# A change to a kernel

A Trainium2 kernel in raw Bass. Each change is traced through the code before it is run; then its result is given, and at the end why.

## The inputs

From the reference program:

~~~python
D_MODEL = 1024
BATCH = 1
SEQ = 256
DEPTH = 1
GRID_W = 64
CTX_LEN = 256
HEAD_DIM = 64
N_Q_HEADS = 8
N_KV_HEADS = 2
Q_PER_KV = N_Q_HEADS // N_KV_HEADS
ATTN_WIDTH = N_Q_HEADS * HEAD_DIM
KV_WIDTH = N_KV_HEADS * HEAD_DIM
WINDOW = 128
BLOCK = 128
ROPE_BASE = 10000.0
ROPE_PAIRS = HEAD_DIM // 4
CONV_WIDTH = D_MODEL // 2
CONV_K = 3
PEER_HEADS = 8
PEER_KEY_DIM = 256
PEER_N_KEYS = 128
PEER_N_EXPERTS = PEER_N_KEYS * PEER_N_KEYS
PEER_TOPK = 16
PEER_CHUNK = 128
N_MOD = 6
EPS = 1e-6
NEG_INF = -1e30
PROJ_SIZES = (ATTN_WIDTH, KV_WIDTH, KV_WIDTH, CONV_WIDTH, CONV_WIDTH, CONV_WIDTH, D_MODEL, D_MODEL)
PROJ_WIDTH = sum(PROJ_SIZES)
PROJ_SPLITS = tuple(int(s) for s in np.cumsum(PROJ_SIZES)[:-1])
KV_START = ATTN_WIDTH
KV_END = ATTN_WIDTH + 2 * KV_WIDTH
DEPTH_2 = 2
N_HEADS = 16
N_KV_HEADS_2 = 4
ROT_DIM = HEAD_DIM // 4
ROPE_THETA = 500000.0
MOBA_BLOCK = 256
MOBA_TOPK = 3
MOBA_QCHUNK = 32
D_FF = 2816
CONV_W = 3
N_A = DEPTH_2 // 2
N_B = DEPTH_2 - N_A
def setup_inputs(seed=0):
    out = dict(first_inputs(seed))
    for name, value in second_inputs(seed + 1).items():
        if name != "x":
            out[name + "_2"] = value
    return out
def setup_inputs(seed=0):
    import zlib
    import numpy as np
    out = dict(_drawn_inputs(seed))
    spreads = {}
    factors = {'attn_sink': 8.0,
     'attn_norm_2': 8.0,
     'kv_norm_2': 8.0,
     'sinks_b_2': 61.225,
     'ffn_norm_2': 4.712,
     'conv_b_2': 8.0,
     'final_norm_2': 8.316}
    for name, (base, spread) in spreads.items():
        noise = np.random.default_rng([zlib.crc32(name.encode()), seed]).standard_normal(out[name].shape)
        drawn = base * np.exp(spread * noise) if base else spread * noise
        out[name] = jnp.asarray(drawn.astype(out[name].dtype))
    for name, factor in factors.items():
        out[name] = (out[name] * factor).astype(out[name].dtype)
    return out
~~~

## The kernel

This version passes the check below. Parts that the changes do not touch are left out, as marked.

~~~python
from contextlib import ExitStack
import numpy as np
import concourse.bass as bass
from concourse import mybir
F32 = mybir.dt.float32
F32R = mybir.dt.float32r
U32 = mybir.dt.uint32
I32 = mybir.dt.int32
ALU = mybir.AluOpType
ACT = mybir.ActivationFunctionType
AX = mybir.AxisListType
P = 128
T = 256
TB = T // P
D = 1024
KT = D // P
HD = 64
EPS = 1e-6
NEG = -1e30
LOWEST = -3.0e38
SCALE = HD ** -0.5
HEADS_1 = 8
CONV_TILES = 4
# ... lines 24 to 34 stand in the diff
CHOSEN = PEER_HEADS * TOPK
HEADS_2 = 16
# ... lines 37 to 42 left out
SLOTS = 3
CHUNK = 2048
WIDE = 256
# ... lines 46 to 57 left out
    free, places, before, last = [0, 1, 2, 8, 9, 3, 4], [], [], {}
# ... lines 59 to 65 left out
        last[place] = n
# ... lines 67 to 72 left out
C_IDENT = 0
C_ONES = C_IDENT + P
C_MEAN = C_ONES + P
# ... lines 76 to 82 stand in the diff
C_COS = C_DUP + 2 * P
C_SIN = C_COS + T
C_MASK = C_SIN + T
C_END = C_MASK + 10 * P
# ... lines 87 to 100 left out
def shape_constants():
    c = np.zeros((P, C_END), np.float32)
    c[:, C_IDENT:C_IDENT + P] = np.eye(P)
    for m in range(P):
        d, base = m % HD, m - m % HD
        quarter, half = HD // 4, HD // 2
        first = (d % half) < quarter
# ... lines 108 to 120 left out
        c[m, C_SIN:C_SIN + T] = np.sin(ang.astype(np.float64))
        if d < 16:
            c[m, C_FREQ] = np.float32(500000.0) ** (np.float32(-2 * (d % 8)) / np.float32(16))
# ... lines 124 to 126 left out
    q, k = np.arange(P)[:, None], np.arange(P)[None, :]
    low, up, strict = (np.where(v, 0.0, NEG) for v in (k <= q, k >= q, k > q))
# ... lines 129 to 134 stand in the diff
        self.eng, self.sem, self.n = eng, sem, 0
        self.before = 0
    def mark(self, ins):
        ins.then_inc(self.sem, 1)
        self.n = self.n + 1
    def settle(self):
        self.eng.wait_ge(self.sem, self.before + self.n)
    def fence(self):
        self.eng.sem_inc(self.sem, 1)
# ... lines 144 to 147 left out
    def link(self, ins):
        self.mark(ins)
        self.settle()
def build(nc, a, out):
    ctx = ExitStack()
    with ctx:
        def sb(name, shape, dt=F32):
            return ctx.enter_context(nc.sbuf_tensor(name, shape, dt))
        def sem(name):
            return ctx.enter_context(nc.semaphore(name))
        const = sb("const", [P, C_END])
        vcol = sb("vcol", [P, V_END])
        posi = sb("posi", [P, T], I32)[:, :]
# ... lines 161 to 169 stand in the diff
        gain2 = sb("gain2", [P, KT])[:, :]
        turn = sb("turn", [P, 2, T])
        rcol = sb("rcol", [P, TB])[:, :]
        def over(*shapes):
            with ExitStack() as inner:
                return [inner.enter_context(nc.sbuf_tensor(name, shape, dt)) for name, shape, dt in shapes]
        (wlow,) = over(("wlow", [P, SLOTS, CHUNK], F32R))
        wring = sb("wring", [P, SLOTS, CHUNK])
        head_sc, hits = over(("head_sc", [P, TB, PEER_HEADS, 2 * N_KEYS], F32), ("hits", [P, 2, TOPK, TOPK], F32))
        whigh = sb("whigh", [P, SLOTS, CHUNK], F32R)
        g_high, g_low = over(("g_high", [P, FF_TILES, T], F32R), ("g_low", [P, FF_TILES, T], F32R))
        _, c_high, c_low = over(("before_c", [P, 40 * T], F32), ("c_high", [P, KT, T], F32R),
                                ("c_low", [P, KT, T], F32R))
        _, f_high, f_low = over(("before_f", [P, 44 * T], F32), ("f_high", [P, KT, T], F32R),
                                ("f_low", [P, KT, T], F32R))
        arena = sb("arena", [P, 64 * T])
        xT = sb("xT", [P, KT, T])
        hT = sb("hT", [P, KT, T])
        cT = sb("cT", [P, KT, T])
        a_high, a_low = over(("a_high", [P, KT, T], F32R), ("a_low", [P, KT, T], F32R))
# ... lines 190 to 192 left out
        scores = sb("scores", [P, 2, 8 * P])
# ... lines 194 to 215 left out
        spare = probsT[:, :, :].rearrange("p q n -> p (q n)")
# ... lines 217 to 221 left out
        banks = ctx.enter_context(nc.psum_tensor("banks", [P, 8, 512], F32))
        def region(tiles, at):
            return arena[:, at:at + tiles * T].rearrange("p (k t) -> p k t", k=tiles)
        q1 = region(4, 0)
        kraw = arena[:, 4 * T:6 * T]
        kdup1 = region(4, 6 * T).rearrange("p (g b) t -> p g (b t)", g=2)
        v1 = arena[:, 10 * T:12 * T].rearrange("p (b n) -> p b n", b=4)
# ... lines 229 to 233 left out
        q2, k2 = region(KT, 0), region(KT, KT * T)
        v2 = arena[:, 2 * KT * T:3 * KT * T].rearrange("p (b n) -> p b n", b=TB)
        o2 = region(KT, 3 * KT * T)
        raw = arena[:, 4 * KT * T:4 * KT * T + 4 * T].rearrange("p (b n) -> p b n", b=2)
        kdup2 = region(KV_HEADS_2, 36 * T)
        cbuf = tmp[:, :, :].rearrange("p b (j t) -> p b j t", j=2)
        silu = scores[:, 0, 0:2 * T]
        ubuf = spare[:, 0:4 * T].rearrange("p (s j t) -> p s j t", s=2, j=2)
        ring = [arena[:, s * PAIR:(s + 1) * PAIR] for s in range(8)]
# ... lines 243 to 255 stand in the diff
        peer_acc = hT[:, :, :].rearrange("p (b k) t -> p b (k t)", b=TB)
        ident = const[:, C_IDENT:C_IDENT + P]
        ones = const[:, C_ONES:C_ONES + P]
        averaging = const[:, C_MEAN:C_MEAN + P]
        ident_in, const_in = sem("ident_in"), sem("const_in")
        vec_in, more_in = sem("vec_in"), sem("more_in")
        x_in, ctx_in, keys_in = sem("x_in"), sem("ctx_in"), sem("keys_in")
        landed = [sem(f"landed{s}") for s in range(SLOTS)]
        cond_ready = sem("cond_ready")
        squares_added, squares_pooled, pool_step = sem("squares_added"), sem("squares_pooled"), sem("pool_step")
        norm_squares, norm_sums, norm_root = sem("norm_squares"), sem("norm_sums"), sem("norm_root")
        gain_ready, ratio_ready = sem("gain_ready"), sem("ratio_ready")
        scale_ready, x_scaled = sem("scale_ready"), sem("x_scaled")
        rcol_made, rcol_read = sem("rcol_made"), sem("rcol_read")
        gate_taken, value_taken = sem("gate_taken"), sem("value_taken")
# ... lines 271 to 287 stand in the diff
        g_made, g_rounded = sem("g_made"), sem("g_rounded")
        final_ready = sem("final_ready")
# ... lines 290 to 380 left out
        finish_quads = [g["finish_quad"] for g in every_group if g["last"]]
        def sinks_before(g):
# ... lines 383 to 388 stand in the diff
            return norm * KT // 2 + (tiles + 1) // 2
        proj2 = [[("q", n) for n in range(4)] + [("k", n) for n in range(4)] + [("v", n) for n in range(4)],
# ... lines 391 to 395 left out
        chunks = []
        fills = [0] * SLOTS
        splits = 0
        def add(src, used, kts=KT, split=True):
            nonlocal splits
            slot = len_of_ring[0] % SLOTS
            len_of_ring[0] += 1
            c = dict(src=src, used=used, slot=slot, kts=kts, landed=16 * (fills[slot] + 1))
            fills[slot] += 1
            if split:
                c["split"] = splits
                splits += 1
            chunks.append(c)
# ... lines 409 to 418 stand in the diff
        pq_chunks = [add(chunk_of(a["peer_w_q"], i), (pq_made, i + 1), split=False) for i in range(8) if i not in KEPT_HEADS]
        proj2_chunks, wo_chunks, ffn_plan = [], [], []
        for l in range(LAYERS):
# ... lines 422 to 430 left out
            first = splits
# ... lines 432 to 435 left out
            ffn_plan.append(dict(slots=slots, fills=[fills[slots[0]] - 1, fills[slots[1]] - 1, fills[slots[2]]],
                                 split=first))
# ... lines 438 to 449 left out
        def ffn_split(l, kind, i, last=False):
# ... lines 451 to 454 left out
        block = ctx.enter_context(nc.Block())
        @block.sync
        def _(sp):
            held = [None] * SLOTS
            def load(slot, src, used):
                if held[slot] is not None:
                    sp.wait_ge(*held[slot])
                sp.dma_start(wring[:, slot, :], src).then_inc(landed[slot], 16)
# ... lines 463 to 480 stand in the diff
                    c = chunks[at]
                    if c is in_chunks[5]:
                        sp.wait_ge(h_ready, normed(1))
                        sp.dma_start(cT[:, :, :].rearrange("p k t -> p (k t)"), a["peer_sub_keys"]).then_inc(keys_in, 16)
                    if c is pq_chunks[EARLY_HEADS]:
                        sp.wait_ge(mix_made, 8)
                        sp.wait_ge(tile_used, len(DOT_TILES))
# ... lines 488 to 490 left out
                    if c is proj2_chunks[0][0]:
                        sp.wait_ge(row_in[ROW_PLACE[-1]], 16 * (ROW_TURN[-1] + 1))
# ... lines 493 to 521 left out
        def _(pe):
# ... lines 523 to 530 left out
            def tile_pair(bank, c, operand, coming=None, only=(0, 1), columns=0):
                for j in only:
                    if columns % 2 == 0:
                        half = j if c["kts"] == KT else columns // 2
                        if j == 0 or c["kts"] == KT:
                            pe.wait_ge(w_split, 2 * c["split"] + half + 1)
                    at = (columns + j) * P
                    wh, wl = (t[:, c["slot"], :].rearrange("p (k n) -> p k n", k=c["kts"])[:, :, at:at + P]
                              for t in (whigh, wlow))
                    for k in range(c["kts"]):
                        if coming is not None and j == only[0] and k % 2 == 0:
                            pe.wait_ge(coming[0], coming[1] + k // 2 + 1)
                        mm = passes(banks[:, bank, j * T:(j + 1) * T],
                                    (lambda k: wh[:, k, :], lambda k: wl[:, k, :]),
                                    (lambda k: operand[0][:, k, :], lambda k: operand[1][:, k, :]),
                                    k, k == 0, k == c["kts"] - 1)
                return mm
            def plain_tile(bank, h, rhs, j, coming=False):
# ... lines 549 to 555 left out
                for k in range(KT):
                    if coming:
                        pe.wait_ge(shifted, k + 1)
# ... lines 559 to 561 left out
            def token_major(dst, c, operand, tb, lo, width):
                for k in range(KT):
                    mm = passes(dst, tuple((lambda k, t=t: t[:, c["slot"], :].rearrange("p (k n) -> p k n", k=KT)
                                            [:, k, lo:lo + width]) for t in (whigh, wlow)),
# ... lines 566 to 572 stand in the diff
                for k in range(KT):
                    if k % 2 == 0:
                        pe.wait_ge(norm_squares, (norms * KT + k) // 2 + 1)
                    mm = nc.tensor.matmul(norm_bank(norms), averaging, src[:, k, :], start=(k == 0),
                                          stop=(k == KT - 1))
                mm.then_inc(norm_sums, 1)
                norms += 1
            def norm_sum_added(src=hT):
                nonlocal norms
# ... lines 582 to 588 stand in the diff
                norms += 1
            def scale_columns(which):
                pe.wait_ge(scale_ready, which + 1)
                for b in range(TB):
# ... lines 593 to 634 stand in the diff
                          for t in (whigh, wlow))
                pe.wait_ge(w_split, 2 * c["split"] + half + 1)
                for k in range(KT):
                    if k % 2 == 0 and half == 0:
                        pe.wait_ge(h_ready, normed(j, k + 2))
                    mm = passes(banks[:, 3 + 3 * half, j * T:(j + 1) * T], (lambda k: wh[:, k, :], lambda k: wl[:, k, :]),
                                (lambda k: high_low[j][0][:, k, :], lambda k: high_low[j][1][:, k, :]), k, k == 0,
                                k == KT - 1)
                if j == 1:
                    mm.then_inc(kv_made, 1)
            def score(plan, g):
# ... lines 646 to 648 left out
                if plan["which"] > 0:
                    pe.wait_ge(roped2, (None, 5, 10)[plan["which"]] + g["first"] // 4)
# ... lines 651 to 688 left out
                        mm = nc.tensor.matmul(banks[:, g["bank"], (h % 8) * HD:(h % 8 + 1) * HD],
                                              probsT[:, e % 4, b * P:(b + 1) * P],
                                              plan["v"][:, kb, plan["vcol"](h):plan["vcol"](h) + HD],
                                              start=(kb == 0), stop=(kb == blocks - 1))
# ... lines 693 to 710 left out
            def wo_rows(l, i, only=(0, 1)):
                c = wo_chunks[l][i]
                halves = []
                for kk in only:
                    pe.wait_ge(w_split, 2 * c["split"] + kk + 1)
                    halves.append([t[:, c["slot"], :].rearrange("p (k n) -> p k n", k=2)[:, kk, :]
                                   for t in (whigh, wlow)])
                def product(t, kk, w):
                    at, k = slice(t * P, (t + 1) * P), 2 * i + kk
                    for n, (w, x) in enumerate(((w[0], a_high), (w[0], a_low), (w[1], a_high))):
                        mm = nc.tensor.matmul(banks[:, t // 2, (t % 2) * T:(t % 2 + 1) * T], w[:, at], x[:, k, :],
                                              start=(k == 0 and t % 2 == 0 and n == 0), stop=(k == KT - 1 and n == 2),
                                              skip_group_check=True)
# ... lines 724 to 731 left out
                for kk, w in zip(only, halves):
                    for t in range(KT):
                        mm = product(t, kk, w)
                if only[-1] == 1:
                    mm.then_inc(wo_used, 1)
# ... lines 737 to 753 stand in the diff
                    pe.wait_ge(proj_read, 2)
                    for g in range(2):
# ... lines 756 to 762 stand in the diff
                                         start=True, stop=True).then_inc(dup_made, 1)
                    pe.wait_ge(roped, 2)
                    for b4 in range(4):
                        mm = nc.tensor.transpose(banks[:, 5, b4 * P:(b4 + 1) * P], kv_turned[:, b4 * P:(b4 + 1) * P], ident)
                    mm.then_inc(kv_made, 1)
                if slot == FIRST_SLOT:
                    pe.wait_ge(dup_read, 2)
                    pe.wait_ge(kv_read, 3)
# ... lines 771 to 785 left out
            pe.wait_ge(mod_ready, 2)
# ... lines 787 to 1037 left out
        def _(act):
# ... lines 1039 to 1043 left out
            def copy(dst, src):
                return nc.scalar.activation(dst, src, ACT.Copy)
# ... lines 1046 to 1054 left out
            def round_next():
                c = next(split_next, None)
                if c is not None:
                    round_weights(c["slot"], c["kts"], c["landed"])
            norms = 0
            def square(src, ready, count, step=1, dst=hT):
                nonlocal norms
                if norms >= 1:
                    act.wait_ge(norm_sums, norms)
                for g in range(4):
                    act.wait_ge(ready, count + (g + 1) * step)
                    nc.scalar.activation(dst[:, 2 * g:2 * g + 2, :], src[:, 2 * g:2 * g + 2, :],
                                         ACT.Square).then_inc(norm_squares, 1)
                norms += 1
            def sqrt(norm):
                act.wait_ge(norm_sums, norm + 1)
                nc.scalar.activation(root[:, norm % 2, :], norm_bank(norm), ACT.Sqrt,
                                     bias=const[:, C_EPS:C_EPS + 1]).then_inc(norm_root, 1)
# ... lines 1073 to 1075 left out
            def round_gained(part, gain, high, groups=range(4)):
                for g in groups:
                    act.wait_ge(x_part, part + g + 1)
                    for k in (2 * g, 2 * g + 1):
                        ins = nc.scalar.activation(high[:, k, :], xT[:, k, :], ACT.Copy, scale=gain[:, k:k + 1])
                    ins.then_inc(h_rounded, 1)
            def columns_out(which):
                act.wait_ge(rcol_made, which + 1)
                copy(rcol, banks[:, 7, 0:TB]).then_inc(rcol_read, 1)
            def rows_out(i):
# ... lines 1086 to 1126 stand in the diff
            for d in (sg_a, sg_c):
                dests += [(d, part) for part in range(4)]
            def exps(g):
                width = g["blocks"] * P
                act.wait_ge(max_ready, g["n"] + 1)
                for j, h in enumerate(g["heads"]):
                    part = scores[:, g["n"] % 2, j * width:(j + 1) * width]
# ... lines 1134 to 1140 left out
            def probs_out(g):
                for quad, e in g["quads"]:
                    act.wait_ge(quad_turned, quad + 1)
                    if e >= 4:
                        act.wait_ge(pv_made, e - 3)
                    copy(probsT[:, e % 4, :], banks[:, 4 + quad % 2, :]).then_inc(quad_copied, 1)
            def heads_out(plan, g):
# ... lines 1148 to 1152 left out
                copy(plan["high"][part], plan["o"][part]).then_inc(o_rounded, 1)
# ... lines 1154 to 1159 left out
                if slot in at:
                    exps(at[slot])
# ... lines 1162 to 1182 stand in the diff
                        nc.scalar.activation(cos2[:, :], tmp[:, 0, T:2 * T], ACT.Sin).then_inc(tables_ready, 1)
                at = plan["at"]
# ... lines 1185 to 1193 left out
                if slot == 21:
                    act.wait_ge(z_made, 1)
                    copy(flat(z_high), flat(zconv[:, :, :])).then_inc(z_rounded, 1)
# ... lines 1197 to 1380 left out
            for b in range(TB):
# ... lines 1382 to 1388 left out
                nc.scalar.activation(coef[:, 2 * b:2 * b + 1], coef[:, 2 * b:2 * b + 1], ACT.Identity,
                                     bias=const[:, C_EPS:C_EPS + 1], scale=1.0 / D).then_inc(row_mean, 1)
                act.wait_ge(row_mean, b + 1)
                nc.scalar.activation(rcol[:, b:b + 1], coef[:, 2 * b + 1:2 * b + 2], ACT.Sqrt,
                                     bias=coef[:, 2 * b:2 * b + 1], scale=1.0 / D).then_inc(row_root, 1)
                act.wait_ge(row_inverse, b + 1)
                act.wait_ge(rows_gained, 2 * b + 2)
                nc.scalar.activation(tok_a[:, b, 512:D], tok_a[:, b, 512:D], ACT.Copy,
# ... lines 1397 to 1405 stand in the diff
                    pool.wait_ge(tile_used, n - 3)
                pool.dma_start(dot_tiles[n % 4], a["w_mod_t"][(tile - 2 * KT) * P:(tile - 2 * KT + 1) * P, :]
# ... lines 1408 to 1421 left out
            for n, norm in enumerate((6,)):
                for g in range(1, 4):
                    pool.wait_ge(norm_squares, 4 * norm + g + 1)
                    ins = nc.gpsimd.tensor_tensor(sums, sums, hT[:, 2 * g:2 * g + 2, :].rearrange("p k t -> p (k t)"), ALU.add)
                    if g < 3:
                        ins.then_inc(pool_step, 1)
# ... lines 1428 to 1432 left out
        def _(dve):
# ... lines 1434 to 1437 left out
            def angles():
# ... lines 1439 to 1452 left out
                V.tensor_scalar(tmp[:, 0, T:2 * T], turns, -1.0, float(np.pi / 2), ALU.mult, ALU.add).then_inc(angles_ready, 1)
            split_next = iter(to_split)
            def low_weights(slot, kts, count, only=(0, 1)):
                for j, (w, high, low) in enumerate(zip(*(half_views(slot, kts, t) for t in (wring, whigh, wlow)))):
                    if j not in only:
                        continue
                    dve.wait_ge(w_rounded, count + (j + 1))
                    V.tensor_tensor(low, w, high.bitcast(F32), ALU.subtract).then_inc(w_split, 1)
            def low_next():
                c = next(split_next, None)
                if c is not None:
                    low_weights(c["slot"], c["kts"], 2 * c["split"])
            def low_pair(dst, src, high):
                return V.tensor_tensor(dst, src, high.bitcast(F32), ALU.subtract)
# ... lines 1467 to 1484 stand in the diff
                    dve.wait_ge(norm_squares, 4 * norm + 2 * half + 2)
                    step.mark(V.tensor_tensor(flat(squares[:, at:at + 2, :]), flat(squares[:, at:at + 2, :]),
                                              flat(squares[:, at + 2:at + 4, :]), ALU.add))
                step.settle()
                V.tensor_tensor(flat(squares[:, 0:2, :]), flat(squares[:, 0:2, :]), flat(squares[:, 4:6, :]), ALU.add
                                ).then_inc(squares_added, 1)
            def low_group(norm, gain, high, low, g):
                dve.wait_ge(h_rounded, normed(norm, 2 * g + 2))
                for k in (2 * g, 2 * g + 1):
                    ins = V.scalar_tensor_tensor(out=low[:, k, :], in0=xT[:, k, :], scalar=gain[:, k:k + 1],
                                                 in1=high[:, k, :].bitcast(F32), op0=ALU.mult, op1=ALU.subtract)
                ins.then_inc(h_ready, 1)
# ... lines 1497 to 1546 stand in the diff
            dot_next = iter(range(len(DOT_TILES)))
            def dot_tile():
# ... lines 1549 to 1551 left out
                V.tensor_tensor_reduce(out=w, in0=w, in1=c_row, scale=1.0, scalar=0.0, op0=ALU.mult, op1=ALU.add,
                                       accum_out=mod[:, DOT_TILES[n], 0:1]).then_inc(tile_used, 1)
# ... lines 1554 to 1556 left out
            def rope_key():
                dve.wait_ge(kv_read, 1)
# ... lines 1559 to 1561 left out
                V.tensor_tensor(kraw[:, 0:T], kraw[:, 0:T], tmp[:, 0, 0:T], ALU.add).then_inc(roped, 1)
# ... lines 1563 to 1620 left out
            def normalise(g):
                half, qb = g["half"], g["qb"]
                dve.wait_ge(exp_ready, exps_before(g) + len(g["heads"]))
                total = expsum[:, half, qb, :]
# ... lines 1625 to 1634 left out
            def low_out(plan, g):
                part = (slice(None), slice(4 * g["half"], 4 * g["half"] + 4), slice(g["qb"] * P, (g["qb"] + 1) * P))
                dve.wait_ge(o_rounded, g["finish"] + 1)
                low_pair(plan["low"][part], plan["o"][part], plan["high"][part]).then_inc(o_ready, 1)
# ... lines 1639 to 1645 left out
                    maxima(at[slot])
            plan = plans[0]
# ... lines 1648 to 1656 stand in the diff
                if slot - BACK - 1 in at and at[slot - BACK - 1]["last"]:
# ... lines 1658 to 1686 left out
            for g in range(8):
                dve.wait_ge(mix_made, g + 1)
                dve.wait_ge(gates_ready, g + 1)
                sl = slice(2 * (g % 4), 2 * (g % 4) + 2)
# ... lines 1691 to 1897 left out
            for l in range(LAYERS):
# ... lines 1899 to 1956 left out
                STEP = 4
# ... lines 1958 to 2037 left out
    rows, at = [], 0
# ... lines 2039 to 2041 left out
        at = end
    sinks = np.concatenate([v["attn_sink"][0], v["sinks_b_2"][0]])
    return np.ascontiguousarray(np.concatenate([np.concatenate(rows).T, np.tile(sinks, (P, 1))], axis=1))
# ... lines 2045 to 2083 left out
~~~

## The check

Each version is built for the chip and then run in the instruction-level simulator with its race detector on. The run must end, and the outputs must be finite and agree with the reference within bounds. A version can fail by a data race, a semaphore race, a deadlock, NaN or inf, wrong values, a read of memory that it has not written, or a refusal by the build. The simulator fills memory that was never written with NaN and refuses most reads of bytes that still belong to an earlier tile. The race detector takes semaphore waits and drains, with what follows from them, as order. Queue order serves between TensorE's matmuls and transposes, except in the row-tile case below; on another engine it does not order a compute instruction's write after an earlier compute instruction's read, whatever the distance. It also counts as data races, when nothing orders them, two engines on one PSUM bank and 32-partition quadrant, reads included; two matmuls from different row tiles of one tiling mode into one bank and quadrant; and two Pool instructions in which different Q7 cores both read or both write the same 16 partitions, the cores being counted from each operand's start partition. A wait on an engine's compute instruction covers its earlier compute instructions. Most reads of SBUF or PSUM bytes last written under another tensor's name are refused, padding included.

## Change 1, to the kernel above

~~~diff
--- before.py
+++ after.py
@@ -24,11 +24,10 @@
 W_IN_CHUNKS = [2, 0, 1] + list(range(3, 17))
 MOD_TILES = 6 * KT
 MODS_EARLY = 2 * KT // 2
-MODS_DVE = [1, 4]
-MODS_PE = [i for i in range(MODS_EARLY) if i not in MODS_DVE]
+MOD_ORDER = list(range(KT // 2, KT)) + list(range(KT // 2))
+QUADS, QUAD = 4, 32
 DOT_TILES = list(range(2 * KT, 3 * KT)) + list(range(4 * KT, 5 * KT)) + list(range(3 * KT, 4 * KT)) + list(range(5 * KT, 6 * KT))
 DOTS_MIXED = 3 * KT
-ROWS_1 = len(MODS_PE)
 PEER_HEADS = 8
 N_KEYS = 128
 TOPK = 16
@@ -76,7 +75,8 @@
 C_FREQ = C_MEAN + P
 C_EPS = C_FREQ + 1
 C_IOTA = C_EPS + 1
-C_EARLY = C_IOTA + TOPK + 14
+C_QUADS = C_IOTA + TOPK
+C_EARLY = C_QUADS + 14
 C_ROT1 = C_EARLY
 C_ROT2 = C_ROT1 + P
 C_DUP = C_ROT2 + P
@@ -129,6 +129,8 @@
     for n, m in ((1, low), (4, up), (8, strict), (9, low)):
         c[:, C_MASK + n * P:C_MASK + (n + 1) * P] = m
     c[:, C_IOTA:C_IOTA + TOPK] = np.arange(TOPK)
+    for quad in range(QUADS):
+        c[quad * QUAD:quad * QUAD + 2, C_QUADS:C_QUADS + 2] = np.eye(2)
     return c
 class Steps:
     def __init__(self, eng, sem):
@@ -161,9 +163,9 @@
         sinks = sb("sinks", [P, 24])[:, :]
         cos2 = sb("cos2", [P, T])
         sin2 = sb("sin2", [P, T])
-        csil = sb("csil", [P, KT, 2])
+        csil = sb("csil", [P, KT, QUAD])
         mod = sb("mod", [P, MOD_TILES, 2])
-        mod_row = sb("mod_row", [2, 2, WIDE])
+        mod_row = sb("mod_row", [P, 2, WIDE])
         c_row = sb("c_row", [P, D])[:, :]
         sb("align", [P, ALIGN])
         gain1 = sb("gain1", [P, 3, KT])
@@ -243,13 +245,13 @@
         ring += [t[:, :, :].rearrange("p b d -> p (b d)") for t in (tok_a, tok_b)]
         kept = {h: ring[place].rearrange("p (k n) -> p k n", k=KT) for h, place in KEPT_HEADS.items()}
         keysT = cT[:, :, :].rearrange("p k t -> p (k t)").rearrange("p (h n) -> p h n", n=P)
-        mod_sum = spare[:, 0:len(MODS_DVE) * 2 * WIDE].rearrange("p (n s w) -> p n s w", n=len(MODS_DVE), s=2)
         dot_tiles = [region(4, 56 * T), region(4, 60 * T), hT[:, 0:4, :], hT[:, 4:8, :]]
         dot_tiles = [t.rearrange("p k t -> p (k t)") for t in dot_tiles]
         z_high, z_low = c_high[:, 0:4, :], c_low[:, 0:4, :]
         o_high, o_low = c_high[:, 4:8, :], c_low[:, 4:8, :]
         mod_early = [arena[:, i * CHUNK:(i + 1) * CHUNK].rearrange("p (k n) -> p k n", k=KT) for i in range(MODS_EARLY)]
-        ctx_squares, x_squares = region(KT, 0), region(KT, 24 * T)
+        ctx_squares = scores[:, :, :].rearrange("p b (k t) -> p (b k) t", t=T)
+        x_squares = region(KT, 24 * T)
         kv_turned = arena[:, 32 * T:34 * T]
         h2tok = scores
         final_rows, row_squares = tok_b[:, 0, :], tok_b[:, 1, :]
@@ -271,17 +273,17 @@
         mod_rows, mod_row_read = sem("mod_rows"), sem("mod_row_read")
         mod_made, mod_ready = sem("mod_made"), sem("mod_ready")
         mod_in = [sem(f"mod_in{i}") for i in range(MODS_EARLY)]
-        mod_added, mod_columns_made = sem("mod_added"), sem("mod_columns_made")
         c_row_in, c_row_ready = sem("c_row_in"), sem("c_row_ready")
         tile_in, tile_used = [sem(f"tile_in{i}") for i in range(4)], sem("tile_used")
         gates_ready = sem("gates_ready")
+        csil_clear, shift_ready = sem("csil_clear"), sem("shift_ready")
         scaled, h_ready = sem("scaled"), sem("h_ready")
         kv_made, kv_read = sem("kv_made"), sem("kv_read")
         proj_made, proj_read = sem("proj_made"), sem("proj_read")
         rot_made, roped = sem("rot_made"), sem("roped")
         dup_made, dup_read = sem("dup_made"), sem("dup_read")
         w_rounded, w_split = sem("w_rounded"), sem("w_split")
-        h_rounded, shifted, shifted_x = sem("h_rounded"), sem("shifted"), sem("shifted_x")
+        h_rounded, shifted = sem("h_rounded"), sem("shifted")
         z_made, z_rounded, z_ready = sem("z_made"), sem("z_rounded"), sem("z_ready")
         o_rounded, o_ready = sem("o_rounded"), sem("o_ready")
         merge_made, merge_rounded, merge_ready = sem("merge_made"), sem("merge_rounded"), sem("merge_ready")
@@ -383,6 +385,8 @@
             return sum(f["last"] and f["sink0"] is not None for f in every_group[:g["n"]])
         def exps_before(g):
             return sum(len(f["heads"]) for f in every_group[:g["n"]])
+        def mod_bank(p):
+            return 7 if p < KT // 2 else 6 + p % 2
         def norm_bank(norm):
             return banks[:, (4, 5, 4, 6, 7, 6, 6, 6)[norm], 0:T]
         def normed(norm, tiles=KT):
@@ -409,10 +413,10 @@
             return c
         len_of_ring = [0]
         in_chunks = []
-        in_order = [1, 0] + list(range(2, len(W_IN_CHUNKS)))
+        in_order = [1, 2, 0] + list(range(3, len(W_IN_CHUNKS)))
         for i in in_order:
             in_chunks.append(add(chunk_of(a["w_in"], W_IN_CHUNKS[i]), (proj_made, i) if i else (kv_made, 2)))
-        in_chunks[0:2] = in_chunks[1], in_chunks[0]
+        in_chunks[0:3] = in_chunks[2], in_chunks[0], in_chunks[1]
         out_chunks = [add(chunk_of(w, i), (mix_made, 4 * b + 2 * i + 2), kts=4)
                       for b, w in enumerate((a["w_attn_out"], a["w_conv_out"])) for i in range(2)]
         mix_chunks = [add(chunk_of(a["w_mix_out"], i), (mix_made, 9 + i)) for i in range(4)]
@@ -463,18 +467,19 @@
                 held[slot] = used
             def load_mod(i):
                 sp.dma_start(mod_early[i].rearrange("p k n -> p (k n)"), chunk_of(a["w_mod"], i)).then_inc(mod_in[i], 16)
-            for i in range(3):
+            sp.dma_start(xT[:, :, :].rearrange("p k t -> p (k t)"), a["x"]).then_inc(x_in, 16)
+            at = 0
+            for n, i in enumerate(MOD_ORDER):
+                if n == KT // 2:
+                    load(chunks[at]["slot"], chunks[at]["src"], chunks[at]["used"])
+                    at += 1
                 load_mod(i)
-            sp.dma_start(xT[:, :, :].rearrange("p k t -> p (k t)"), a["x"]).then_inc(x_in, 16)
-            load_mod(3)
+            load(chunks[at]["slot"], chunks[at]["src"], chunks[at]["used"])
+            at += 1
+            sp.dma_start(cT[:, :, :].rearrange("p k t -> p (k t)"), a["ctx"]).then_inc(ctx_in, 16)
+            load(chunks[at]["slot"], chunks[at]["src"], chunks[at]["used"])
+            at += 1
             sp.dma_start(c_row, a["c_rows"]).then_inc(c_row_in, 16)
-            for i in range(4, MODS_EARLY):
-                load_mod(i)
-            sp.dma_start(cT[:, :, :].rearrange("p k t -> p (k t)"), a["ctx"]).then_inc(ctx_in, 16)
-            at = 0
-            while at < SLOTS:
-                load(chunks[at]["slot"], chunks[at]["src"], chunks[at]["used"])
-                at += 1
             sp.dma_start(const[:, C_EARLY:], a["const"][:, C_EARLY:]).then_inc(const_in, 16)
             for l in range(LAYERS + 1):
                 while at < len(chunks):
@@ -566,7 +571,6 @@
                                 tuple((lambda k, t=t: t[:, k, tb * P:(tb + 1) * P]) for t in operand),
                                 k, k == 0, k == KT - 1, w_moves=True)
                 return mm
-            pe.wait_ge(ident_in, 16)
             norms = 0
             def norm_sum(src=hT):
                 nonlocal norms
@@ -582,7 +586,7 @@
                 if norms == 6:
                     pe.wait_ge(squares_pooled, 1)
                 else:
-                    pe.wait_ge(squares_added, {3: 1, 4: 2, 5: 3, 7: 4}[norms])
+                    pe.wait_ge(squares_added, {1: 1, 3: 2, 4: 3, 5: 4, 7: 5}[norms])
                 for k in range(2):
                     mm = nc.tensor.matmul(norm_bank(norms), averaging, src[:, k, :], start=(k == 0), stop=(k == 1))
                 mm.then_inc(norm_sums, 1)
@@ -593,42 +597,56 @@
                     mm = nc.tensor.matmul(banks[:, 7, b:b + 1], rstd[0:1, 0, b * P:(b + 1) * P], ones[0:1, 0:1],
                                           start=True, stop=True)
                 mm.then_inc(rcol_made, 1)
+            def mod_chunk(p):
+                pe.wait_ge(mod_in[MOD_ORDER[p]], 16)
+                if p >= 2:
+                    pe.wait_ge(mod_row_read, p - 1)
+                for k in range(KT):
+                    quad = slice(k % QUADS * QUAD, (k % QUADS + 1) * QUAD)
+                    mm = nc.tensor.matmul(banks[quad, 2 + p % 2, 0:WIDE], csil[:, k, :], mod_early[MOD_ORDER[p]][:, k, :],
+                                          start=(k < QUADS), stop=(k >= KT - QUADS))
+                mm.then_inc(mod_rows, 1)
             def mod_turn(p):
                 pe.wait_ge(mod_row_read, p + 1)
+                if p > KT // 2:
+                    pe.wait_ge(shift_ready, max(1, p - KT // 2 - 1))
                 for j in range(2):
-                    t = 2 * MODS_PE[p] + j
-                    mm = nc.tensor.transpose(banks[:, 7, 2 * t:2 * t + 2], mod_row[:, p % 2, j * P:(j + 1) * P],
-                                             ident[0:2, 0:2])
+                    t = 2 * MOD_ORDER[p] + j
+                    mm = nc.tensor.matmul(banks[:, mod_bank(p), 2 * t:2 * t + 2], mod_row[:, p % 2, j * P:(j + 1) * P],
+                                          const[:, C_QUADS:C_QUADS + 2], start=True, stop=True)
                 mm.then_inc(mod_made, 1)
-            def mod_chunk(p):
-                pe.wait_ge(mod_in[MODS_PE[p]], 16)
-                for k in range(KT):
-                    mm = nc.tensor.matmul(banks[0:2, p % 2, WIDE:2 * WIDE], csil[:, k, :], mod_early[MODS_PE[p]][:, k, :],
-                                          start=(k == 0), stop=(k == KT - 1))
-                mm.then_inc(mod_rows, 1)
-                if p > 0:
+            def first_projection(g):
+                c = in_chunks[1]
+                for j in range(2):
+                    if g == 0:
+                        pe.wait_ge(w_split, 2 * c["split"] + j + 1)
+                    if j == 0:
+                        pe.wait_ge(h_ready, normed(0, 2 * g + 2))
+                    wh, wl = (t[:, c["slot"], :].rearrange("p (k n) -> p k n", k=KT)[:, :, j * P:(j + 1) * P]
+                              for t in (whigh, wlow))
+                    for k in (2 * g, 2 * g + 1):
+                        for n, (w, x) in enumerate(((wh, a_high), (wh, a_low), (wl, a_high))):
+                            mm = nc.tensor.matmul(banks[:, 0, j * T:(j + 1) * T], w[:, k, :], x[:, k, :],
+                                                  start=(k == 0 and j == 0 and n == 0), stop=(k == KT - 1 and n == 2),
+                                                  skip_group_check=True)
+                if g == 3:
+                    mm.then_inc(proj_made, 1)
+            pe.wait_ge(cond_ready, 1)
+            for p in range(KT // 2):
+                mod_chunk(p)
+                if p == 0:
+                    pe.wait_ge(ident_in, 16)
+                else:
                     mod_turn(p - 1)
-                if p == ROWS_1 - 1:
-                    mod_turn(p)
-            def mod_columns(n):
-                pe.wait_ge(mod_added, n + 1)
-                for j in range(2):
-                    t = 2 * MODS_DVE[n] + j
-                    for which in range(2):
-                        mm = nc.tensor.matmul(banks[:, 7, 2 * t + which:2 * t + which + 1],
-                                              mod_sum[:, n, which, j * P:(j + 1) * P], ones[:, 0:1], start=True,
-                                              stop=True)
-                mm.then_inc(mod_columns_made, 1)
-            pe.wait_ge(cond_ready, 1)
-            for p in range(ROWS_1):
-                mod_chunk(p)
                 if p == 1:
                     norm_sum()
-                if p == 3:
-                    mod_columns(0)
-            mod_columns(1)
-            pe.wait_ge(norm_squares, KT)
-            norm_sum(ctx_squares)
+            mod_turn(KT // 2 - 1)
+            for p in range(KT // 2, KT):
+                mod_chunk(p)
+                mod_turn(p)
+                if p > KT // 2:
+                    first_projection(p - KT // 2 - 1)
+            first_projection(3)
             def key_value(j, half):
                 c = in_chunks[0]
                 wh, wl = (t[:, c["slot"], :].rearrange("p (k n) -> p k n", k=KT)[:, :, half * P:(half + 1) * P]
@@ -737,17 +755,19 @@
             plan = plans[0]
             for slot in range(plan["slots"]):
                 i, j = divmod(slot, 2)
-                if slot == 2:
+                if slot == 3:
+                    norm_sum_added(ctx_squares)
+                if slot == 4:
                     for which in range(2):
                         key_value(which, 0)
                         key_value(which, 1)
-                if i < 16:
+                if 0 < i < 16:
                     if j == 0 and i >= 2:
                         pe.wait_ge(proj_read, i - 1)
-                    mm = tile_pair(i % 2, in_chunks[i + 1], high_low[0], (h_ready, 0) if slot == 0 else None, only=(j,))
+                    mm = tile_pair(i % 2, in_chunks[i + 1], high_low[0], only=(j,))
                     if j == 1:
                         mm.then_inc(proj_made, 1)
-                if slot == 5:
+                if slot == 6:
                     pe.wait_ge(kv_read, 2)
                     nc.tensor.matmul(banks[:, 3, 0:T], const[:, C_ROT1:C_ROT1 + P], kraw[:, 0:T], start=True,
                                      stop=True).then_inc(rot_made, 1)
@@ -756,7 +776,7 @@
                         nc.tensor.matmul(banks[:, 5 + g, :], const[:, C_ROT1:C_ROT1 + P],
                                          q1[:, 2 * g:2 * g + 2, :].rearrange("p k t -> p (k t)"), start=True,
                                          stop=True).then_inc(rot_made, 1)
-                if slot == 7:
+                if slot == 8:
                     pe.wait_ge(roped, 1)
                     for g in range(2):
                         nc.tensor.matmul(banks[:, 3 + g, :], const[:, C_DUP + g * P:C_DUP + (g + 1) * P], kraw,
@@ -1086,41 +1106,45 @@
                 act.wait_ge(mod_rows, i + 1)
                 if i >= 2:
                     act.wait_ge(mod_made, i - 1)
-                copy(mod_row[:, i % 2, :], banks[0:2, i % 2, WIDE:2 * WIDE]).then_inc(mod_row_read, 1)
+                copy(mod_row[:, i % 2, :], banks[:, 2 + i % 2, 0:WIDE]).then_inc(mod_row_read, 1)
+            def round_shifted(k2, group, which, src, high):
+                for k in (2 * k2, 2 * k2 + 1):
+                    ins = nc.scalar.activation(high[:, k, :], src[:, k, :], ACT.Identity,
+                                               bias=mod[:, group * KT + k, which:which + 1])
+                ins.then_inc(h_rounded, 1)
             act.wait_ge(vec_in, 16)
-            nc.scalar.activation(csil[:, :, :].rearrange("p k s -> p s k"),
+            act.wait_ge(csil_clear, 1)
+            nc.scalar.activation(csil[:, :, 0:2].rearrange("p k s -> p s k"),
                                  vcol[:, V_C:V_C + 16].rearrange("p (s k) -> p s k", s=2), ACT.Silu).then_inc(cond_ready, 1)
-            for p in range(ROWS_1):
-                if p == 1:
-                    square(xT, x_in, 16, step=0)
+            square(xT, x_in, 16, step=0)
+            for p in range(KT // 2):
+                rows_out(p)
                 if p == 2:
-                    act.wait_ge(c_row_in, 16)
-                    nc.scalar.activation(c_row, c_row, ACT.Silu).then_inc(c_row_ready, 1)
                     act.wait_ge(ident_in, 16)
                     sqrt(0)
-                if p == 5:
-                    act.wait_ge(mod_rows, 1)
-                    square(cT, ctx_in, 16, step=0, dst=ctx_squares)
+            round_next()
+            act.wait_ge(scaled, KT)
+            for p in range(KT // 2, KT):
                 rows_out(p)
+                if p > KT // 2:
+                    act.wait_ge(shift_ready, p - KT // 2)
+                    round_shifted(p - KT // 2 - 1, 0, 0, hT, a_high)
+            act.wait_ge(shift_ready, KT // 2)
+            round_shifted(3, 0, 0, hT, a_high)
             round_next()
-            def shift(dst, count, group, which, high=None):
+            square(cT, ctx_in, 16, step=0, dst=ctx_squares)
+            round_next()
+            sqrt(1)
+            for g in range(4):
+                act.wait_ge(scaled, KT + 2 * g + 2)
+                round_shifted(g, 0, 1, cT, c_high)
+            act.wait_ge(c_row_in, 16)
+            nc.scalar.activation(c_row, c_row, ACT.Silu).then_inc(c_row_ready, 1)
+            def shift(dst, count, group, which):
                 for k in range(KT):
                     act.wait_ge(scaled, count + k + 1)
-                    ins = nc.scalar.activation(dst[:, k, :], dst[:, k, :], ACT.Identity,
-                                               bias=mod[:, group * KT + k, which:which + 1])
-                    ins.then_inc(shifted_x if high is not None else shifted, 1)
-                    if high is not None and k % 2:
-                        act.wait_ge(shifted_x, count + k + 1)
-                        copy(high[:, k - 1:k + 1, :], dst[:, k - 1:k + 1, :]).then_inc(h_rounded, 1)
-            def round_norm(count, src, high):
-                for g in range(4):
-                    act.wait_ge(scaled, count + 2 * g + 2)
-                    copy(high[:, 2 * g:2 * g + 2, :], src[:, 2 * g:2 * g + 2, :]).then_inc(h_rounded, 1)
-            shift(hT, 0, 0, 0, a_high)
-            round_next()
-            sqrt(1)
-            shift(cT, KT, 0, 1, c_high)
-            round_next()
+                    nc.scalar.activation(dst[:, k, :], dst[:, k, :], ACT.Identity,
+                                         bias=mod[:, group * KT + k, which:which + 1]).then_inc(shifted, 1)
             dests = [(q1, 0), (q1, 1)]
             for d in (gb, gc, gu):
                 dests += [(d, 0), (d, 1)]
@@ -1162,21 +1186,21 @@
             plan = plans[0]
             for slot in range(plan["slots"]):
                 i, j = divmod(slot, 2)
+                if slot == 4:
+                    act.wait_ge(kv_made, 1)
+                    copy(kraw, banks[:, 3, :]).then_inc(kv_read, 1)
+                    act.wait_ge(kv_made, 2)
+                    copy(kv_turned, banks[:, 6, :]).then_inc(kv_read, 1)
+                if slot == 8:
+                    for g in range(2):
+                        act.wait_ge(dup_made, g + 1)
+                        copy(kdup1[:, g, :], banks[:, 3 + g, :]).then_inc(dup_read, 1)
+                    act.wait_ge(kv_made, 3)
+                    copy(v1.rearrange("p b n -> p (b n)"), banks[:, 5, :]).then_inc(kv_read, 1)
                 if j == 1 and i < 16:
-                    if i == 1:
-                        act.wait_ge(kv_made, 1)
-                        copy(kraw, banks[:, 3, :]).then_inc(kv_read, 1)
-                        act.wait_ge(kv_made, 2)
-                        copy(kv_turned, banks[:, 6, :]).then_inc(kv_read, 1)
                     dst, part = dests[i]
                     act.wait_ge(proj_made, i + 1)
                     copy(flat(dst[:, 2 * part:2 * part + 2, :]), banks[:, i % 2, :]).then_inc(proj_read, 1)
-                    if i == 3:
-                        for g in range(2):
-                            act.wait_ge(dup_made, g + 1)
-                            copy(kdup1[:, g, :], banks[:, 3 + g, :]).then_inc(dup_read, 1)
-                        act.wait_ge(kv_made, 3)
-                        copy(v1.rearrange("p b n -> p (b n)"), banks[:, 5, :]).then_inc(kv_read, 1)
                     if i == 5:
                         act.wait_ge(angles_ready, 1)
                         nc.scalar.activation(sin2[:, :], tmp[:, 0, 0:T], ACT.Sin)
@@ -1397,9 +1421,10 @@
                                      scale=rcol[:, b:b + 1]).then_inc(out_half, 1)
         @block.gpsimd
         def _(pool):
+            nc.gpsimd.memset(csil[:, :, :], 0.0).then_inc(csil_clear, 1)
             for n, tile in enumerate(DOT_TILES):
                 if n == 0:
-                    pool.wait_ge(mod_rows, ROWS_1)
+                    pool.wait_ge(mod_rows, MODS_EARLY)
                 if n == 2:
                     pool.wait_ge(h_ready, normed(1, 0))
                 if n >= 4:
@@ -1467,18 +1492,16 @@
             def norm_inverse(i):
                 dve.wait_ge(norm_root, i + 1)
                 step.link(V.reciprocal(rstd[:, i % 2, :], root[:, i % 2, :]))
-            def scale(dst, src, i, gain, ready, pairs=None, norm=None):
-                def low(g):
-                    dve.wait_ge(h_rounded, normed(norm, 2 * g + 2))
-                    sl = slice(2 * g, 2 * g + 2)
-                    low_pair(pairs[1][:, sl, :], dst[:, sl, :], pairs[0][:, sl, :]).then_inc(h_ready, 1)
+            def scale(dst, src, i, gain, ready):
                 for k in range(KT):
                     V.scalar_tensor_tensor(out=dst[:, k, :], in0=src[:, k, :], scalar=gain[:, k:k + 1],
                                            in1=rstd[:, i % 2, :], op0=ALU.mult, op1=ALU.mult).then_inc(ready, 1)
-                    if pairs is not None and k % 2 and k > 1:
-                        low(k // 2 - 1)
-                if pairs is not None:
-                    low(3)
+            def low_shifted(norm, g, which, src, high, low):
+                dve.wait_ge(h_rounded, normed(norm, 2 * g + 2))
+                for k in (2 * g, 2 * g + 1):
+                    ins = V.scalar_tensor_tensor(out=low[:, k, :], in0=src[:, k, :], scalar=mod[:, k, which:which + 1],
+                                                 in1=high[:, k, :].bitcast(F32), op0=ALU.add, op1=ALU.subtract)
+                ins.then_inc(h_ready, 1)
             def add_squares(norm, squares):
                 for half in range(2):
                     at = 4 * half
@@ -1497,50 +1520,39 @@
             def low_gained(norm, gain, high, low):
                 for g in range(4):
                     low_group(norm, gain, high, low, g)
-            def modulation(first, last):
+            def modulation(first, last, p):
                 bias = vcol[:, V_BMOD + first:V_BMOD + last].unsqueeze(2).to_broadcast([P, last - first, 2])
                 return V.tensor_tensor(mod[:, first:last, :],
-                                       banks[:, 7, 2 * first:2 * last].rearrange("p (t s) -> p t s", s=2), bias, ALU.add)
+                                       banks[:, mod_bank(p), 2 * first:2 * last].rearrange("p (t s) -> p t s", s=2),
+                                       bias, ALU.add)
             def gains(n, group, which, norm):
                 return V.scalar_tensor_tensor(out=gain1[:, n, :], in0=mod[:, group * KT:(group + 1) * KT, which],
                                               scalar=1.0, in1=vcol[:, norm:norm + KT], op0=ALU.add, op1=ALU.mult)
-            def mod_by_rows(n):
-                w = mod_early[MODS_DVE[n]]
-                dve.wait_ge(mod_in[MODS_DVE[n]], 16)
-                for k in range(KT):
-                    step.settle()
-                    for which in range(2):
-                        total = mod_sum[:, n, which, :]
-                        if k == 0:
-                            ins = V.tensor_scalar(total, w[:, k, :], csil[:, k, which:which + 1], None, ALU.mult)
-                        else:
-                            ins = V.scalar_tensor_tensor(out=total, in0=w[:, k, :], scalar=csil[:, k, which:which + 1],
-                                                         in1=total, op0=ALU.mult, op1=ALU.add)
-                        if k < KT - 1:
-                            step.mark(ins)
-                        elif which == 0:
-                            step.link(ins)
-                        else:
-                            ins.then_inc(mod_added, 1)
-            dve.wait_ge(cond_ready, 1)
-            mod_by_rows(0)
-            mod_by_rows(1)
             norm_inverse(0)
             low_next()
-            dve.wait_ge(mod_made, ROWS_1)
-            dve.wait_ge(mod_columns_made, len(MODS_DVE))
+            dve.wait_ge(mod_made, KT // 2)
             dve.wait_ge(vec_in, 16)
             dve.wait_ge(x_in, 16)
-            dve.wait_ge(ctx_in, 16)
-            step.link(modulation(0, 2 * KT))
-            dve.sem_inc(mod_ready, 1)
+            step.link(modulation(KT, 2 * KT, 0))
             step.link(gains(0, 1, 0, V_N1))
             step.link(gains(1, 1, 1, V_N1))
-            scale(hT, xT, 0, gain1[:, 0, :], scaled, (a_high, a_low), 0)
+            scale(hT, xT, 0, gain1[:, 0, :], scaled)
+            for g in range(4):
+                dve.wait_ge(mod_made, KT // 2 + g + 1)
+                modulation(2 * g, 2 * g + 2, KT // 2 + g).then_inc(shift_ready, 1)
+                if g > 0:
+                    low_shifted(0, g - 1, 0, hT, a_high, a_low)
+            low_shifted(0, 3, 0, hT, a_high, a_low)
+            dve.sem_inc(mod_ready, 1)
+            low_next()
+            add_squares(1, ctx_squares)
             low_next()
             norm_inverse(1)
-            scale(cT, cT, 1, gain1[:, 1, :], scaled, (c_high, c_low), 1)
-            for _ in range(3):
+            dve.wait_ge(ctx_in, 16)
+            scale(cT, cT, 1, gain1[:, 1, :], scaled)
+            for g in range(4):
+                low_shifted(1, g, 1, cT, c_high, c_low)
+            for _ in range(2):
                 low_next()
             cosb = const[:, C_COS:C_COS + T].unsqueeze(1).to_broadcast([P, 2, T])
             sinb = const[:, C_SIN:C_SIN + T].unsqueeze(1).to_broadcast([P, 2, T])
@@ -1648,9 +1660,9 @@
             dve.wait_ge(c_row_ready, 1)
             for slot in range(5, plan["slots"]):
                 i, j = divmod(slot, 2)
-                if slot == 5:
+                if slot == 6:
                     rope_key()
-                if slot == 6:
+                if slot == 7:
                     rope_query(0)
                     rope_query(1)
                 at = plan["at"]
~~~

### Trace

1. Hunks in diff order.
- Constants: MODS_DVE, MODS_PE and ROWS_1 go. MOD_ORDER becomes [4,5,6,7,0,1,2,3], with QUADS and QUAD. C_QUADS takes two of the 14 pad columns, and C_EARLY keeps its value.
- `csil` becomes [P,8,32]; `mod_row` becomes [P,2,256]; `mod_sum` goes; `ctx_squares` moves from the arena to `scores`.
- Semaphores: `mod_added`, `mod_columns_made` and `shifted_x` go; `csil_clear` and `shift_ready` come.
- `mod_bank`; chunk order [1,2,0,...]; SP load order.
- PE: `squares_added` map, `mod_chunk` in banks 2/3, `mod_turn` in banks 6/7, `first_projection` in bank 0, slots moved by one.
- ACT: `rows_out`, `round_shifted`, kv and dup copies at slots 4 and 8.
- Pool: memset of `csil`. DVE: `low_shifted`, split modulation, `add_squares(1)`, rope slots 6 and 7.

2. Do the new `csil` columns hold anything unwritten? Pool runs `nc.gpsimd.memset(csil[:, :, :], 0.0).then_inc(csil_clear, 1)`. ACT waits `csil_clear, 1` and writes 0:2, and PE waits `cond_ready`. All 32 columns are written and ordered.

3. `mod_chunk`: k=0..3 go to partitions 0, 32, 64, 96 with start, and k=4..7 accumulate with stop at the same places. The Trainium skill's PSUM page has start clear bits per bank and written quadrant, so four starts in one bank do not harm each other. Every matmul has K=128, so these are column tiles, not different row tiles. All 128 partitions are written, and ACT's `copy(mod_row[:, i % 2, :], banks[:, 2 + i % 2, 0:WIDE])` waits `mod_rows, i+1`. Reuse: chunk 2 waits `mod_row_read, 1`, and chunk 7 waits 6. Each covers the read two trips before.

4. `mod_turn`: the stationary operand is `mod_row` [128,128] and the moving one has two columns, eye(2) at partitions 0,1, 32,33, 64,65, 96,97. The product sums the four quadrants and transposes. Other rows are zero times zero. PE waits `ident_in` at p=0 before the first turn; C_QUADS lies below C_EARLY, in the part not covered by the late `const[:, C_EARLY:]` load. The early load itself is left out, but the width is unchanged. Buffer reuse: `rows_out(7)` waits `mod_made, 6`, after turn 5.

5. Could PE write bank 6 or 7 while DVE reads it? Turns 0..3 fill bank 7, columns 16..31. DVE waits `mod_made, 4` and links the read. Turn 4 writes bank 6, unused so far. Turn 5 (bank 7) waits `shift_ready, 1`, after that linked read. Turn 6 (bank 6) waits 1, which is g=0's read of bank 6. Turn 7 waits 2, g=1's read of bank 7. DVE g waits `mod_made, 4+g+1` and reads columns 4g..4g+3, where turn 4+g wrote. The bank clash closes on every trip.

6. Do PE, ACT and DVE block each other here? ACT does rows 0..3, with `sqrt(0)` at p=2; PE issues `norm_sum` at p=1 and ACT squared before row 0. ACT rounds chunk 1, then waits `scaled, 8`. DVE meanwhile needs `norm_root`, `w_rounded`, `mod_made, 4`, all earlier. ACT row 4 follows; turn 4; DVE g=0 raises `shift_ready` to 1; ACT row 5 needs `mod_rows, 6`, reached since chunk 5 waits only `mod_row_read, 4`. ACT rounds group 0, DVE g=1 needs `mod_made, 6` from turn 5, then gives `h_ready` 1; `first_projection(0)` proceeds. Last trip: turn 7, then projection(2) needs `h_ready` 3, from DVE g=3 after `mod_made, 8`. No cycle.

7. `low_shifted` reads `mod` and `hT` that DVE itself wrote, and the skill's VectorE page warns that a same-engine read needs a wait. It waits `h_rounded, g+1`, which ACT raised after waiting `shift_ready, g+1` and `scaled, 8`. The chain orders both. With the new `mod_ready` place, all modulations are complete by `h_rounded, 4`.

8. `first_projection`: start only at k=0, j=0, n=0. At j=1 the first write has cleared bits and overwrites; later groups add. Both halves of `w_split` are awaited at g=0. Stops come at k=7 and `proj_made` rises once, so slots 0 and 1 emit nothing more and the count remains i+1.

9. Chunk order: splits are c1=0, c2=1, c0=2 in ring slots 0, 1, 2. The list before the swap is [c1,c2,c0]; `in_chunks[2], in_chunks[0], in_chunks[1]` gives [c0,c1,c2]. Reuse waits are `proj_made` 1, 2 and `kv_made` 2. SP loads c1, then c2, context, c0. ACT rounds c1, c2, c0 in three calls.

10. DVE makes five `low_next` calls ahead of its slot loop, as formerly. Is the fifth a stall? It needs the fifth chunk, whose slot frees at `proj_made, 2` (PE slot 3), and ACT's rounding in its slot loop, whose lines are left out. ACT's copies at slots 1 and 3 need only `proj_made`, and at slot 4 only key and value, whose `low_shifted` precedes these calls. Nothing printed makes that rounding wait for rope, so no printed cycle results.

11. Context norm: `square` gives `norm_squares` 5..8; `add_squares(1)` waits 6 and 8, settles, and raises `squares_added` to 1. PE slot 3 waits 1 for norms=1; the other keys shift by one. DVE then waits `norm_root, 2`, so the read of `scores` precedes later DVE writes there. `cT` is scaled after ACT's square, through the same root. The key load into `cT` waits `h_ready, 8`, after the last `low_shifted`. `c_high` and `c_low` cover mod chunks 5 and 6, long consumed.

12. Slots: PE slot 4 writes banks 3 and 6; bank 3's last row read and bank 6's modulation read precede `h_ready, 4`. Slot 6 waits `kv_read, 2`, ACT slot 4. DVE rope at 6 and 7 precedes PE slot 8's `roped` waits; ACT copies dup at slot 8. FIRST_SLOT is left out; PE would need it to be at least 8, since `dup_read, 2` follows slot 8. The printed text does not settle it.

13. Dot tiles: `pool.wait_ge(mod_rows, MODS_EARLY)` is 8, so chunk 7's arena bytes are free; tile 2 into `hT` waits `h_ready, 4`, after the last shifted read.

14. `csil` grows by 960 bytes per partition; the total and ALIGN are left out.

15. No fault follows from printed lines. The riskiest access is PE's reuse of banks 6 and 7 beside DVE's modulation, closed by `pe.wait_ge(shift_ready, max(1, p - KT // 2 - 1))`. Residual risk lies in hidden slot numbers and SBUF room. The forecast is a pass.

Verdict before the run: it passes the check (chance of passing: 77 in 100).

### Result

The version passed the check. It also gave the right result on a Trainium2 chip.

## Why change 1 passed

A near version failed with a data race:

~~~text
PsumBankConflict: PSUM bank conflict (core 0): PE WRITE(banks) and the earlier DVE READ(banks) both use PSUM bank 7, partitions 0-31, and nothing orders them: the earlier instruction is DVE instruction #15 and engine PE is only synchronized with DVE instructions through #14.
Prior Instruction I-11024 : DVE TensorTensor wait:S[mod_made]>=5 out=[dt.float32@mod_set:[[96, 128], [1, 4]]] in=[dt.float32@banks_set+3584:[[4096, 128], [1, 4]], dt.float32@vcol_set+16:[[520, 128], [1, 2], [0, 2]]] op=AluOpType.add  update:S[shift_ready]++1
[cut]
~~~

From that version to this one (the hunks that bear on the fault; one other is left out):

~~~diff
--- before.py
+++ after.py
@@ -386,4 +386,6 @@
         def exps_before(g):
             return sum(len(f["heads"]) for f in every_group[:g["n"]])
+        def mod_bank(p):
+            return 7 if p < KT // 2 else 6 + p % 2
         def norm_bank(norm):
             return banks[:, (4, 5, 4, 6, 7, 6, 6, 6)[norm], 0:T]
@@ -607,7 +609,9 @@
             def mod_turn(p):
                 pe.wait_ge(mod_row_read, p + 1)
+                if p > KT // 2:
+                    pe.wait_ge(shift_ready, max(1, p - KT // 2 - 1))
                 for j in range(2):
                     t = 2 * MOD_ORDER[p] + j
-                    mm = nc.tensor.matmul(banks[:, 7, 2 * t:2 * t + 2], mod_row[:, p % 2, j * P:(j + 1) * P],
+                    mm = nc.tensor.matmul(banks[:, mod_bank(p), 2 * t:2 * t + 2], mod_row[:, p % 2, j * P:(j + 1) * P],
                                           const[:, C_QUADS:C_QUADS + 2], start=True, stop=True)
                 mm.then_inc(mod_made, 1)
@@ -1517,8 +1521,9 @@
                 for g in range(4):
                     low_group(norm, gain, high, low, g)
-            def modulation(first, last):
+            def modulation(first, last, p):
                 bias = vcol[:, V_BMOD + first:V_BMOD + last].unsqueeze(2).to_broadcast([P, last - first, 2])
                 return V.tensor_tensor(mod[:, first:last, :],
-                                       banks[:, 7, 2 * first:2 * last].rearrange("p (t s) -> p t s", s=2), bias, ALU.add)
+                                       banks[:, mod_bank(p), 2 * first:2 * last].rearrange("p (t s) -> p t s", s=2),
+                                       bias, ALU.add)
             def gains(n, group, which, norm):
                 return V.scalar_tensor_tensor(out=gain1[:, n, :], in0=mod[:, group * KT:(group + 1) * KT, which],
@@ -1535,5 +1540,5 @@
             for g in range(4):
                 dve.wait_ge(mod_made, KT // 2 + g + 1)
-                modulation(2 * g, 2 * g + 2).then_inc(shift_ready, 1)
+                modulation(2 * g, 2 * g + 2, KT // 2 + g).then_inc(shift_ready, 1)
                 if g > 0:
                     low_shifted(0, g - 1, 0, hT, a_high, a_low)
~~~

The place most easily broken is where PE's turns of the shift chunks overlap DVE's `modulation` reads. DVE's first such read waits `mod_made` 5, so turn 4 is done, while PE goes on to turn 5.

In the near version every turn wrote bank 7. The message names the DVE read: `mod_made` >= 5, `banks_set+3584` (7 × 512, so bank 7, columns 0 to 3), raising `shift_ready`. That is the g=0 read. The PE write is not identified by number, but the printed order leaves only turn 5: turn 4 precedes the read, and turn 6 follows `first_projection(0)`, whose `h_ready` 1 DVE raises after that read. That turn waits `mod_row_read` 6, and ACT's `rows_out(5)` precedes its first `shift_ready` wait, so PE's knowledge of DVE likely ended with the last `scaled`. Turn 5 writes columns 4 to 7, but disjoint columns do not help. The rule, from the message and the Trainium skill's PSUM page, is by bank and quadrant.

Here `mod_bank` puts turn 4 and its read in bank 6 and turn 5 in bank 7, and `pe.wait_ge(shift_ready, max(1, p - KT // 2 - 1))` makes turn 5 wait for that read too. Turn 6 waits 1, for bank 6; turn 7 waits 2, for g=1's read of bank 7. Each of the two measures alone seems enough for turn 5 (not run). Bank 7's earlier read is linked before `scaled` reaches 8.

The trace in hindsight. One detail is false: step 1 says that PE's slots moved by one, but key and value moved by two, from slot 2 to slot 4; only the slots 5 and 7 moved by one, to 6 and 8. Step 12 uses the right slots, so nothing rests on it. Step 5 decided it: it ran turns 4 to 7 against DVE's reads with their banks and `shift_ready` values, and these recount correctly. It covers exactly the pair that failed in the near version. Three doubts rested on left-out lines: the fifth `low_next` in step 10, FIRST_SLOT in step 12, and the SBUF total in step 14. The pass settles all three for this build and simulator run, and the chip run gave the right result as well.

To carry over. When a batched PSUM product is split so that one engine reads early columns while PE writes later ones, check each read against the next PE write by bank and quadrant, not by column. For each such write, find a different bank or quadrant, or a wait that covers that read.
